# A change to a kernel

A Trainium2 kernel in raw Bass. Each change is traced through the code before it is run; then its result is given, and at the end why.

## The inputs

From the reference program:

~~~python
D_MODEL = 1024
BATCH = 1
SEQ = 512
DEPTH = 1
MEM_LEN = 256
N_ATT_HEADS = 8
ATT_HEAD_DIM = 64
ATT_WIDTH = N_ATT_HEADS * ATT_HEAD_DIM
N_RWKV_HEADS = 8
RWKV_HEAD_DIM = 64
RWKV_WIDTH = N_RWKV_HEADS * RWKV_HEAD_DIM
MIX_WIDTH = ATT_WIDTH + RWKV_WIDTH
MOBA_BLOCK = 256
MOBA_TOP_BLOCKS = 3
MOBA_Q_CHUNK = 16
DECAY_LORA = 64
ICLR_LORA = 64
VRES_LORA = 32
GATE_LORA = 128
RWKV_GN_EPS = 64e-5
N_MEM_HEADS = 4
MEM_HEAD_DIM = D_MODEL // N_MEM_HEADS
N_EXPERTS = 32
N_EXPERT_GROUPS = 8
EXPERTS_PER_GROUP = N_EXPERTS // N_EXPERT_GROUPS
TOP_K = 2
D_EXPERT = 512
MOE_ROW_BLOCK = 128
LN_EPS = 1e-5
RMS_EPS = 1e-6
NEG_INF = -1e30
DEEPNORM_ALPHA = (2 * DEPTH) ** 0.25
DEEPNORM_BETA = (8 * DEPTH) ** -0.25
SHIFT_COLS = 3 * RWKV_WIDTH + DECAY_LORA + ICLR_LORA + GATE_LORA
IN_COLS = 3 * ATT_WIDTH + SHIFT_COLS
RWKV_SPLITS = (RWKV_WIDTH, 2 * RWKV_WIDTH, 3 * RWKV_WIDTH, 3 * RWKV_WIDTH + DECAY_LORA, 3 * RWKV_WIDTH + DECAY_LORA + ICLR_LORA)
~~~

The reference program's inputs, by name, type and shape:

~~~text
x: float32 [1, 512, 1024]
mem: float32 [1, 256, 1024]
w_in: float32 [1, 1024, 3328]
w_in_vres: float32 [0, 1024, 32]
mu_shift: float32 [1, 1792]
mu_vres: float32 [0, 32]
w0: float32 [1, 512]
w_decay_up: float32 [1, 64, 512]
a0: float32 [1, 512]
w_iclr_up: float32 [1, 64, 512]
v0: float32 [0, 512]
w_vres_up: float32 [0, 32, 512]
w_gate_up: float32 [1, 128, 512]
k_k: float32 [1, 512]
k_a: float32 [1, 512]
r_k: float32 [1, 8, 64]
lnx_g: float32 [1, 512]
lnx_b: float32 [1, 512]
attn_out_g: float32 [1, 512]
w_out: float32 [1, 1024, 1024]
w_mem_q: float32 [1, 1024, 1024]
w_mem_kv: float32 [1, 1024, 2048]
w_mem_o: float32 [1, 1024, 1024]
w_router: float32 [1024, 32]
b_router: float32 [32]
w_exp_gate: float32 [1, 32, 1024, 512]
w_exp_up: float32 [1, 32, 1024, 512]
w_exp_down: float32 [1, 32, 512, 1024]
ln_g: float32 [1, 3, 1024]
ln_b: float32 [1, 3, 1024]
~~~

## The kernel

This version passes the check below. Parts that the changes do not touch are left out, as marked.

~~~python
from contextlib import ExitStack
import concourse.bass as bass
from concourse import mybir
ALU = mybir.AluOpType
ACT = mybir.ActivationFunctionType
F32 = mybir.dt.float32
I32 = mybir.dt.int32
U32 = mybir.dt.uint32
AX_X = mybir.AxisListType.X
P = 128
S = 512
D = 1024
KT = D // P
NT = S // P
# ... lines 15 to 24 left out
NE = 32
NGRP = 8
EPG = NE // NGRP
DE = 512
FT = DE // P
CAP = 64
WARM = 8
UNREAD = (26, 6, 8)
TOP_K = 2
# ... lines 34 to 49 left out
def hybrid_decoder_trunk(nc, x, x_t, mem_t, params, w_in, w_decay_up, w_iclr_up, w_gate_up, w_out, w_mem_q, w_mem_kv, w_mem_o, w_router,
                         b_router, w_exp_gate, w_exp_up, w_exp_down, ln_g, ln_b, out):
    ctx = ExitStack()
    with ctx:
        def sb(name, shape, dt=F32):
            return ctx.enter_context(nc.sbuf_tensor(name, shape, dt))
        def sem(name):
            return ctx.enter_context(nc.semaphore(name))
# ... lines 58 to 61 left out
        dve_step, act_step, pool_step = sem("dve_step"), sem("act_step"), sem("pool_step")
        steps = {"dve": 0, "act": 0, "pool": 0}
        def link(eng, ins):
            name, step = {id(nc.vector): ("dve", dve_step), id(nc.scalar): ("act", act_step),
                          id(nc.gpsimd): ("pool", pool_step)}[id(eng)]
            steps[name] += 1
            ins.then_inc(step, 1)
            eng.wait_ge(step, steps[name])
        tpair = ctx.enter_context(nc.psum_tensor("tpair", [P, 2, 512], F32))
        cpair = ctx.enter_context(nc.psum_tensor("cpair", [P, 2, 512], F32))
        bank = ([tpair[:, i, :] for i in range(2)] + [cpair[:, i, :] for i in range(2)]
                + [ctx.enter_context(nc.psum_tensor(f"bank{i}", [P, 512], F32)) for i in range(4, 8)])
        ident = sb("ident", [P, P])
        blkones = sb("blkones", [P, P])
# ... lines 76 to 101 left out
        half = [slice(0, 64), slice(64, 128)]
# ... lines 103 to 118 left out
        w_here = [sem(f"w_here{i}") for i in range(3)]
# ... lines 120 to 130 left out
        class Norm:
            def __init__(self, i):
                self.i = i
                self.here, self.added, self.var_done, self.rooted, self.centred, self.shifted = (
                    sem(f"ln{i}_{n}") for n in ("here", "added", "var_done", "rooted", "centred", "shifted"))
# ... lines 136 to 152 left out
            def root(self, act, t):
                act.wait_ge(self.var_done, t + 1)
                nc.scalar.activation(rstd[:, t:t + 1], rstd[:, t:t + 1], ACT.Sqrt).then_inc(self.rooted, 1)
# ... lines 156 to 162 left out
        x_back, wo_full, wo_read = sem("x_back"), sem("wo_full"), n1.added
        t1_full, t1_act, t1_dve = sem("t1_full"), sem("t1_act"), sem("t1_dve")
        x1T = arT
        A = ExitStack()
        with A:
# ... lines 168 to 181 left out
            with A1:
# ... lines 183 to 220 left out
                    return tile_of(vf, j) if kind == "V" else {"K": kf, "R": rf}[kind][:, j, :]
# ... lines 222 to 228 left out
                with nc.Block() as block:
# ... lines 230 to 326 left out
                    def _(act):
# ... lines 328 to 333 left out
                        for n, (kind, j) in enumerate(jobs):
# ... lines 335 to 369 left out
                            if kind == "nrm":
                                act.wait_ge(nrm_read, j + 1)
                                nc.scalar.activation(sq[:, j, :], sq[:, j, :], ACT.Sqrt).then_inc(rt_done, 1)
# ... lines 373 to 419 left out
                                nc.vector.scalar_tensor_tensor(d, chunked(z) if kind == "V" else z, cols[:, i:i + 1], d,
                                                               ALU.mult, ALU.add).then_inc(shifted, 1)
# ... lines 422 to 435 left out
            with A2:
# ... lines 437 to 552 left out
                with nc.Block() as block:
# ... lines 554 to 589 left out
                    def _(pe):
# ... lines 591 to 733 left out
                        def turned(m):
                            q, j = UNITS[m]
                            for hp in range(2):
                                job = ("turn", m, hp)
                                pe.wait_ge(p_norm, 2 * m + hp + 1)
                                quick_wait_room(pe, job)
                                for k in range(q + 1):
                                    last = nc.tensor.transpose(quick_bank(job)[:, k * P:(k + 1) * P],
                                                               pr[:, m % 2, hp, k * P:(k + 1) * P], ident[:, :])
                                last.then_inc(quick_done(job), 1)
# ... lines 744 to 811 left out
                        def tokens(t):
                            pe.wait_ge(n1.shifted, t + 1)
                            for hf in range(2):
                                job = ("x1T", t, hf)
                                quick_wait_room(pe, job)
                                for k in range(4):
                                    last = nc.tensor.transpose(quick_bank(job)[:, k * P:(k + 1) * P],
                                                               x1[:, t, 4 * hf + k:D:KT], ident[:, :])
                                last.then_inc(quick_done(job), 1)
# ... lines 821 to 873 left out
                    def _(act):
# ... lines 875 to 903 left out
                        def group_root(c):
                            act.wait_ge(gv_done, c + 1)
                            nc.scalar.activation(gv[:, c % 2, :], gv[:, c % 2, :], ACT.Sqrt).then_inc(gsq_done, 1)
# ... lines 907 to 917 left out
                        def turned(m):
                            q, j = UNITS[m]
                            for hp in range(2):
                                nk, job = (q + 1) * P, ("turn", m, hp)
                                quick_wait_full(act, job)
                                copy(prT[:, hp, 0:nk], quick_bank(job)[:, 0:nk]).then_inc(quick_free(job), 1)
# ... lines 924 to 932 left out
                        def heads_root(q):
                            act.wait_ge(ov_done, q + 1)
                            nc.scalar.activation(orm[:, :], orm[:, :], ACT.Sqrt).then_inc(osr_done, 1)
# ... lines 936 to 954 left out
                        def tokens(t):
                            for hf in range(2):
                                job = ("x1T", t, hf)
                                quick_wait_full(act, job)
                                copy(x1T[:, 4 * hf:4 * hf + 4, t * P:(t + 1) * P],
                                     quick_bank(job)[:, :].rearrange("p (k s) -> p k s", k=4)).then_inc(quick_free(job), 1)
# ... lines 961 to 1000 left out
                    def _(dve):
                        V = nc.vector
                        def masked(n):
                            dve.wait_ge(t_full, 7 * n + 1)
                            V.tensor_tensor(gg[:, n % 2, :, :, 1:5, :].rearrange("q h p k c -> q h p (k c)"),
                                            tpair[:, :, :].rearrange("q h (p c) -> q h p c", p=2),
                                            mask[:, :, :, :, :].rearrange("q p b a t -> q p (b a t)").unsqueeze(1)
                                            .to_broadcast([P, 2, 2, 4 * CH]), ALU.mult).then_inc(t_dve, 1)
                        def first_level(n):
                            dve.wait_ge(t_full, 7 * n + 2)
                            V.tensor_tensor(pcb[:, 0, :, :, :, :].rearrange("q g p s c -> q g (p s c)"),
                                            tpair[:, :, 0:384],
                                            base3[:, :, :, :].rearrange("q p s c -> q (p s c)").unsqueeze(1)
                                            .to_broadcast([P, 2, 384]), ALU.add).then_inc(t_dve, 1)
# ... lines 1015 to 1020 left out
                        def transition(n):
                            dve.wait_ge(a0_full, n + 1)
                            V.tensor_tensor(a0b[:, :, :, :].rearrange("q h p c -> q h (p c)"), tpair[:, :, 384:512],
                                            maskT[:, 0:2, :].rearrange("q a t -> q (a t)").unsqueeze(1)
                                            .to_broadcast([P, 2, 2 * CH]), ALU.mult).then_inc(a0_done, 1)
# ... lines 1026 to 1191 left out
        class Lists:
            KEPT = 905
            def __init__(self, flat):
                self.kept = flat[:, 0:self.KEPT]
                self.sel_rows = flat[:, 0:768].rearrange("p (k t f e) -> p k t f e", k=TOP_K, t=NT, f=3)
                self.caps, self.place, self.row_off = flat[:, 768:896], flat[:, 896:904], flat[:, 904:905]
                self.hit = flat[:, 1024:2048].rearrange("p (r c) -> p r c", c=2 * CAP)
                self.counts, self.thresholds = flat[:, 912:944], flat[:, 944:944 + S // CAP - 1]
                self.blk_f, self.most_f = flat[:, 952:952 + S // CAP - 1], flat[:, 960:961]
        more_i = sb("more_i", [P, 1], I32)
        lists_at = sb("lists", [P, SLOT // 2])
        ls = Lists(lists_at)
        stats = lists_at[:, 964:964 + 12 * NT].rearrange("p (t h i) -> p t h i", t=NT, h=2)
        kept_rows = nc.dram_tensor("kept_rows", (P, Lists.KEPT), F32, kind="Internal").ap()
        lists_out, lists_back, asked = sem("lists_out"), sem("lists_back"), sem("asked")
        tabs = sb("tabs", [P, NE, 4], I32)
        hits_done, tab_full, tabs_done = sem("hits_done"), sem("tab_full"), sem("tabs_done")
        place_down, tokens_known = sem("place_down"), sem("tokens_known")
        xg_here = [sem(f"xg_here{s}") for s in range(2)]
        xgt = sb("xgt", [P, 2, D])
        xg, xrow = xgt[:, 0, :], xgt[:, 1, :].rearrange("p (b c) -> p b c", b=2)
# ... lines 1213 to 1218 left out
        def token_columns(pe, ls, blk):
            for k in range(TOP_K):
                pe.wait_ge(hits_done, blk * TOP_K + (k + 1))
                for t in range(NT):
                    last = nc.tensor.matmul(bank[6][0:CAP, 0:NE], ls.hit[:, k * NT + t, 0:CAP], ls.sel_rows[:, k, t, 0, :],
                                            start=(k == 0 and t == 0), stop=(k == TOP_K - 1 and t == NT - 1))
            last.then_inc(tab_full, 1)
        def row_and_gate_columns(pe, ls):
            for k in range(TOP_K):
                for t in range(NT):
                    last = nc.tensor.matmul(bank[7][:, 0:2 * NE], ls.hit[:, k * NT + t, :],
# ... lines 1230 to 1239 stand in the diff
                                    ALU.mult)
            nc.vector.tensor_copy(tabs[:, :, 2].bitcast(F32), bank[7][:, NE:2 * NE]).then_inc(tabs_done, 1)
        HALF = SLOT // 2
        LAST = NE - 1
# ... lines 1244 to 1252 left out
        place_in = [sem(f"place_in{i}") for i in range(NPL)]
# ... lines 1254 to 1264 left out
        def piece(e, i, h):
            return places[number[e, i, h] % NPL]
# ... lines 1267 to 1272 left out
        with B:
# ... lines 1274 to 1276 left out
            qm_full, qm_read = sem("qm_full"), sem("qm_read")
# ... lines 1278 to 1284 left out
            ms_full, ms_max, mp_done, mp_norm = sem("ms_full"), sem("ms_max"), sem("mp_done"), sem("mp_norm")
            mpt_full, mpt_read, mo_full, mo_read = sem("mpt_full"), sem("mpt_read"), sem("mo_full"), sem("mo_read")
            mu_ = [(h, t) for h in range(MH) for t in range(NT)]
            turned = ((bank[2], bank[3]), (bank[4], bank[7]))
# ... lines 1289 to 1303 left out
            oh = sB("oh", [P, 3, NT, NE])
# ... lines 1305 to 1313 left out
            mo2_full = sem("mo2_full")
            route_consts = sem("route_consts")
            router_here, xs_out = sem("router_here"), sem("xs_out")
            t2_full, t2_act, t2_dve = sem("t2_full"), sem("t2_act"), sem("t2_dve")
            lg_full, lg_read, lt_full, aff_done = sem("lg_full"), sem("lg_read"), sem("lt_full"), sem("aff_done")
            oh_both, gates_done = sem("oh_both"), sem("gates_done")
            oh_done, rk_full, ids_done = sem("oh_done"), sem("rk_full"), sem("ids_done")
            flat = "p a b -> p (a b)"
        PE_LAST = (LAST - 1, LAST)
        extra = sb("extra", [P, HALF])
        places += [extra[:, :], lists_at[:, :]]
        halfp, gatec, eps, nmean = blkones[:, 0:2], blkones[:, 2:3], blkones[:, 3:4], blkones[:, 4:4 + NT]
        coefc = blkones[:, 10:11]
        tokc, rowc = blkones[:, 8:9].bitcast(I32), blkones[:, 9:10].bitcast(I32)
        total = blkones[:, 16:16 + 3 * NT].rearrange("p (t i) -> p t i", t=NT)
        xgT = sb("xgT", [P, KT, CAP])
        hs = sb("hs", [P, DE])
        hb, sil = hs[0:CAP, :], hs[CAP:P, :]
        hT = sb("hT", [P, 2, FT, CAP])
        ye = sb("ye", [P, 2, DE])
        comb = ye[:, :, :].rearrange("p a (t c) -> p a t c", t=NT)
# ... lines 1335 to 1341 stand in the diff
        sil_done, h_done = sem("sil_done"), sem("h_done")
        ht_full, ht_read, y_scaled = sem("ht_full"), sem("ht_read"), sem("y_scaled")
        comb_done, comb_full, comb_read = sem("comb_done"), sem("comb_full"), sem("comb_read")
        y_read, acc_full = [sem(f"y_read{i}") for i in range(NT)], sem("acc_full")
        mean_done, square_done, rows_sum = sem("mean_done"), sem("square_done"), sem("rows_sum")
        out_done = sem("out_done")
        f_end, f_cols, f_x, f_out = sem("f_end"), sem("f_cols"), sem("f_x"), sem("f_out")
        f_w = [sem(f"f_w{i}") for i in range(3)]
        f_t, f_xt, f_gu, f_sil, f_h = sem("f_t"), sem("f_xt"), sem("f_gu"), sem("f_sil"), sem("f_h")
        f_ht, f_hr, f_y, f_ys, f_xr = sem("f_ht"), sem("f_hr"), sem("f_y"), sem("f_ys"), sem("f_xr")
        both = (0, 1)
# ... lines 1353 to 1365 stand in the diff
        def down_read(eng, e):
            eng.wait_ge(w_read, read_at[e, DN, 1])
        def rows_out(eng):
            for s in range(2):
                eng.wait_ge(y_out[s], 16 * (LAST - 1) // 2)
        def further_blocks(eng, before, body):
            n = eng.value_load(more_i[0:1, 0:1], min_val=0, max_val=S // CAP - 1)
# ... lines 1373 to 1379 left out
        with nc.Block() as block:
            @block.sync
            def _(sp):
                def memory():
# ... lines 1384 to 1386 left out
                        load_piece(sp, n)
                    load_group(sp, GMO + 1, (qm_full, 4))
# ... lines 1389 to 1394 stand in the diff
                    sp.dma_start(wr[:, :, :], w_router.rearrange("(p k) n -> p k n", k=KT)).then_inc(router_here, 16)
                    sp.dma_start(brb[:, :], b_router.rearrange("(a n) -> a n", a=1).to_broadcast([P, NE]))\
# ... lines 1397 to 1422 left out
                def experts():
# ... lines 1424 to 1428 left out
                    sp.dma_start(kept_rows[:, :], ls.kept).then_inc(lists_out, 16)
# ... lines 1430 to 1434 left out
                    for n in range(NPL, len(stream)):
                        e, i, h = stream[n - NPL]
                        sp.wait_ge(w_read, read_at[e, DN if i == 2 else GU, h])
                        piece_here(sp, n - 4)
                        load_piece(sp, n)
                    def before():
                        down_read(sp, LAST - 2)
                        sp.dma_start(ls2.kept, kept_rows[:, :]).then_inc(lists_back, 16)
                    def body(blk):
                        with sp.Fori(0, NE) as e:
                            sp.wait_ge(f_end, turn_of(blk, e))
                            for i in range(3):
                                for h in range(2):
                                    sp.dma_start(further_piece(i, h), expert_w[i][e][:, h * HALF:(h + 1) * HALF])\
# ... lines 1449 to 1455 stand in the diff
                        if t == 2:
                            for h, src in enumerate((ln_g, ln_b)):
                                sp.dma_start(ln3[:, h, :], src[0, 2:3, :].to_broadcast([P, D])).then_inc(n3.here, 16)
                        sp.dma_start(yb[t], y_v[t * P:(t + 1) * P, :, :]).then_inc(y_read[t], 16)
                    for t in range(NT):
                        sp.wait_ge(n3.shifted, t + 1)
                        sp.dma_start(out[0, t * P:(t + 1) * P, :], ob[t]).then_inc(out_done, 16)
                    sp.wait_ge(out_done, 16 * NT)
                memory()
                routing()
                experts()
# ... lines 1467 to 1472 stand in the diff
                                         channel_multiplier=2, allow_small_or_imprecise_dtypes=True))
                    link(pool, pool.iota(ls.caps[:, :], pattern=[[0, 2], [1, CAP]], base=0, channel_multiplier=0,
                                         allow_small_or_imprecise_dtypes=True))
                    link(pool, pool.memset(ls.row_off[0:CAP, :], 2.0 * OFF))
                    link(pool, pool.memset(ls.row_off[CAP:P, :], 2.0 * OFF + 1.0))
                    link(pool, pool.tensor_tensor(ident4[:, :], ident[:, 0:NE], ident[:, NE:2 * NE], ALU.add))
                    link(pool, pool.tensor_tensor(ident4[:, :], ident4[:, :], ident[:, 2 * NE:3 * NE], ALU.add))
# ... lines 1480 to 1495 left out
                    pool.tensor_tensor(ls.sel_rows[:, :, :, 1, :], oh[:, 0:TOP_K, :, :],
                                       rowv[:, :, :].unsqueeze(3).to_broadcast(wide), ALU.mult).then_inc(ids_done, 1)
# ... lines 1498 to 1504 left out
                    pool.tensor_tensor(blkones[:, 15:16], blkones[:, 14:15], blkones[:, 14:15], ALU.add).then_inc(asked, 1)
                def experts():
# ... lines 1507 to 1509 left out
                    zero_i, one_f = halfp[:, 0:1].bitcast(I32), halfp[:, 1:2]
# ... lines 1511 to 1517 left out
                    def scatter(idx, src):
                        return pool.indirect_dma_start(y_rows[:, :], bass.IndirectOffsetOnAxis(idx.bitcast(U32), 0),
                                                       src, None, bounds_check=below(TOP_K * S * 2), oob_is_err=False)
                    def rows_in(e):
                        pool.wait_ge(xgt_full, e - 1)
                        pool.wait_ge(x_done, 2 * (e - 1))
                        gather(xg[half[e % 2], :], tabs[0:CAP, e, 0:1]).then_inc(xg_here[e % 2], 16)
                    gather(xg[half[1], :], tabs[0:CAP, 1, 0:1]).then_inc(xg_here[1], 16)
                    pool.wait_ge(tabs_done, 1)
# ... lines 1527 to 1532 stand in the diff
                        scatter(tabs[:, e, 1:2], ye[:, e % 2, :]).then_inc(y_out[e % 2], 16)
                    def before():
                        pool.wait_ge(xgt_full, LAST - 1)
                        pool.wait_ge(set_done, 2)
                        rows_out(pool)
                    def body(blk):
                        with pool.Fori(0, NE) as e:
# ... lines 1540 to 1550 stand in the diff
                            pool.wait_ge(f_ys, g)
                            scatter(rowc[:, :], ye[:, 0, :]).then_inc(f_out, 16)
# ... lines 1553 to 1561 stand in the diff
            def _(pe):
                def product(h):
                    pe.wait_ge(mpt_read, 2 * h + 2)
# ... lines 1565 to 1578 left out
                def memory():
                    def tokens(t):
                        pe.wait_ge(n1.shifted, t + 1)
                        for hf in range(2):
                            for k in range(4):
                                c = 4 * hf + k
                                last = nc.tensor.transpose(bank[2 * t + hf][:, k * P:(k + 1) * P],
                                                           x1[:, t, c:D:KT], ident[:, :])
                            last.then_inc(t1_full, 1)
# ... lines 1588 to 1643 left out
                def routing():
                    def tokens(t):
                        pe.wait_ge(n2.shifted, t + 1)
                        for hf in range(2):
                            for k in range(4):
                                c = 4 * hf + k
                                last = nc.tensor.transpose(bank[2 * t + hf][:, k * P:(k + 1) * P],
                                                           x1[:, t, c:D:KT], ident[:, :])
                            last.then_inc(t2_full, 1)
# ... lines 1653 to 1713 left out
                def experts():
# ... lines 1715 to 1718 left out
                    def turned_tokens(src, rows):
                        for k in range(KT):
                            last = turn(bank[0][:, k * CAP:(k + 1) * CAP], src[rows, k:D:KT], rows, k == 0)
                        return last
                    def turned_hidden():
# ... lines 1724 to 1734 stand in the diff
                    def down_terms(b, ht, w, h):
                        for j in range(FT // 2):
                            k = h * FT // 2 + j
                            for m in both:
                                o = j * D + m * 512
                                last = nc.tensor.matmul(bank[b][m * CAP:(m + 1) * CAP, :], ht[:, k, :],
                                                        w(2, h)[:, o:o + 512], start=(k == 0), stop=(k == FT - 1))
                        return last
                    def tokens(e):
                        pe.wait_ge(xg_here[e % 2], 16 * (e // 2 + 1))
                        turned_tokens(xg, half[e % 2]).then_inc(xgt_full, 1)
                    def gate_up(e, h):
# ... lines 1747 to 1753 stand in the diff
                    def down(e):
                        pe.wait_ge(ht_read, e + 1)
                        if e and e < LAST:
                            pe.wait_ge(y_scaled, e)
                        for h in range(2):
                            piece_here(pe, number[e, 2, h])
                            down_terms(5 if e < LAST else 0, hT[:, e % 2, :, :], lambda i, h: piece(e, i, h), h)\
                                .then_inc(w_read, 1)
                    def tables_turned():
                        pe.wait_ge(comb_done, 1)
                        for a in range(2):
                            for t in range(NT):
                                last = nc.tensor.transpose(bank[6 + a][:, t * P:(t + 1) * P], comb[:, a, t, :], ident[:, :])
                        last.then_inc(comb_full, 1)
                    tokens(0)
                    for e in range(LAST - 1):
                        gate_up(e, 0)
# ... lines 1771 to 1782 stand in the diff
                        with pe.Fori(0, NE) as e:
                            g = turn_of(blk, e)
                            pe.wait_ge(f_x, g * 16)
                            turned_tokens(xf, half[0]).then_inc(f_t, 1)
# ... lines 1787 to 1794 stand in the diff
                            pe.wait_ge(f_w[2], g * 32)
                            down_terms(5, hT[:, 0, :, :], further_piece, 0)
# ... lines 1797 to 1812 stand in the diff
                        else:
                            pe.wait_ge(rows_sum, t)
                        for hf in range(2):
                            for k in range(TOP_K if t == 2 else 1):
# ... lines 1817 to 1820 left out
                    def combined(t, a, alone):
                        for hf in range(2):
                            c = slice(hf * CAP, (hf + 1) * CAP)
                            last = nc.tensor.matmul(bank[acc[t][hf]][:, :], combT[c, a, t * P:(t + 1) * P],
                                                    ye[c, a, :], start=(a == 0), stop=(a == 1 and alone))
                        return last
                    pe.wait_ge(comb_read, 2)
# ... lines 1828 to 1833 stand in the diff
                    for t in (2, 3):
                        combined(t, 0, False)
# ... lines 1836 to 1842 left out
            def _(act):
                def memory():
                    def tokens(b):
                        t, hf = divmod(b, 2)
                        act.wait_ge(t1_full, b - 3)
                        nc.scalar.activation(x1T[:, 4 * hf:4 * hf + 4, t * P:(t + 1) * P],
                                             bank[b][:, :].rearrange("p (k s) -> p k s", k=4),
                                             ACT.Copy).then_inc(t1_act, 1)
# ... lines 1851 to 1859 left out
                    def query(n):
                        act.wait_ge(qm_full, n + 1)
                        nc.scalar.activation(qmT[:, q_order[n], :], bank[q_order[n]][:, :], ACT.Copy).then_inc(qm_read, 1)
                    for n in range(5):
                        query(n)
                    for n in range(len(mu_) + 3):
# ... lines 1866 to 1875 left out
                        if n >= NT + 2 and (n - NT - 2) % NT == 0:
                            h = (n - NT - 2) // NT
                            for m in range(MT):
# ... lines 1879 to 1881 left out
                                nc.scalar.activation(pmT[:, h % 2, m, :], turned[h % 2][m][:, :], ACT.Copy)\
# ... lines 1883 to 1885 left out
                    out(MH - 1)
                def routing():
# ... lines 1888 to 1893 stand in the diff
                    for t in range(NT - 1):
                        n2.root(act, t)
                        if t == 2:
                            tokens(0)
                            tokens(1)
# ... lines 1899 to 1904 left out
                    nc.scalar.activation(lg[:, 0:(NT - 1) * P], bank[0][:, 0:(NT - 1) * P], ACT.Copy).then_inc(lg_read, 1)
                    tokens(2 * (NT - 1))
                    act.wait_ge(lt_full, 1)
                    nc.scalar.activation(sa[:, 1, 0:NT - 1, :].rearrange("p t e -> p (t e)"),
                                         bank[1][:, 0:(NT - 1) * NE], ACT.Sigmoid).then_inc(aff_done, 1)
                    act.wait_ge(lt_full, 2)
                    nc.scalar.activation(sa[:, 1, NT - 1, :], bank[3][:, (NT - 1) * NE:P],
                                         ACT.Sigmoid).then_inc(aff_done, 1)
# ... lines 1913 to 1919 stand in the diff
                        nc.scalar.activation(sil, bank[1 + e % 3][0:CAP, :], ACT.Silu).then_inc(sil_done, 1)
                    def first_rows(e):
                        if e >= 2:
                            act.wait_ge(y_scaled, e - 1)
# ... lines 1924 to 1934 stand in the diff
                    for e in range(LAST - 1):
                        silu(e)
                        if e == 0:
# ... lines 1938 to 1974 stand in the diff
                                act.wait_ge(acc_full, 2 * t + hf - 1)
                                nc.scalar.activation(x3[t][:, hf * 512:(hf + 1) * 512], bank[acc[t][hf]][:, :], ACT.Copy,
                                                     accum_out=total[:, t, hf:hf + 1]).then_inc(copied, 1)
                        act.wait_ge(mean_done, t + 1)
                        nc.scalar.activation(spare[:, t % 2, :], x3[t], ACT.Square, bias=nmean[:, t:t + 1],
# ... lines 1980 to 1987 left out
            def _(dve):
# ... lines 1989 to 2009 left out
                def routing():
# ... lines 2011 to 2064 left out
                    for k, done in ((2, oh_done), (0, oh_both), (1, oh_both)):
                        V.tensor_tensor(oh[:, k, :, :].rearrange("p t (g i) -> p t g i", i=EPG),
                                        gsel.unsqueeze(3).to_broadcast(g4),
# ... lines 2068 to 2073 stand in the diff
                                              .to_broadcast(wide), ALU.mult))
                    link(dve, V.tensor_reduce(ls.place[:, :], ohr[:, :, :, :].rearrange("p k t e -> p (k t) e"), AX_X,
                                              ALU.add))
                    slots_of(dve, ls)
                    link(dve, V.tensor_tensor(w4[:, :, :, :].rearrange("p k t i -> p k (t i)"),
# ... lines 2079 to 2085 stand in the diff
                    link(dve, V.reciprocal(wsel[:, 2, :], wsel[:, 2, :]))
                    link(dve, V.tensor_tensor(wsel[:, 0:TOP_K, :], wsel[:, 0:TOP_K, :], wsel[:, 2, :].unsqueeze(1)
                                              .to_broadcast([P, TOP_K, NT]), ALU.mult))
                    V.tensor_tensor(ls.sel_rows[:, :, :, 2, :], oh[:, 0:TOP_K, :, :],
                                    wsel[:, 0:TOP_K, :].unsqueeze(3).to_broadcast(wide), ALU.mult).then_inc(gates_done, 1)
                    dve.wait_ge(rk_full, 2)
                    link(dve, V.tensor_reduce(ls.counts[:, :], bank[5][:, 0:P].rearrange("p (t e) -> p e t", t=NT), AX_X,
                                              ALU.add))
                    link(dve, V.tensor_reduce(ls.most_f[:, :], ls.counts[:, :], AX_X, ALU.max))
                    link(dve, V.tensor_scalar(ls.blk_f[:, :], ls.thresholds[:, :], ls.most_f[:, 0:1], None, ALU.is_lt))
# ... lines 2096 to 2112 stand in the diff
                    def hidden(e):
                        dve.wait_ge(sil_done, e + 1)
                        V.tensor_tensor(hb, bank[1 + e % 3][CAP:P, :], sil, ALU.mult).then_inc(h_done, 1)
                    def turned(e):
                        dve.wait_ge(ht_full, e + 1)
                        V.tensor_copy(hT[:, e % 2, :, :].rearrange("p k c -> p (k c)"), bank[4][:, 0:FT * CAP])\
                            .then_inc(ht_read, 1)
                    def out_rows(e):
                        dve.wait_ge(x_done, 2 * (e + 1))
                        if e >= 2:
                            dve.wait_ge(y_out[e % 2], 16 * (e // 2))
# ... lines 2124 to 2130 stand in the diff
                        turned(e)
                        out_rows(e)
                    def before():
                        dve.wait_ge(lists_back, 16)
                        rows_out(dve)
                        for e in PE_LAST:
                            dve.wait_ge(xg_here[e % 2], 16 * (e // 2 + 1))
                        dve.wait_ge(y_scaled, LAST - 1)
                    def body(blk):
                        dve.wait_ge(f_end, turn_of(blk, 0))
# ... lines 2141 to 2148 stand in the diff
                            V.tensor_tensor(hb, bank[1][CAP:P, :], sil, ALU.mult).then_inc(f_h, 1)
                            dve.wait_ge(f_ht, g)
                            V.tensor_copy(hT[:, 0, :, :].rearrange("p k c -> p (k c)"), bank[4][:, 0:FT * CAP])\
                                .then_inc(f_hr, 1)
# ... lines 2153 to 2164 stand in the diff
                    def summed(t):
                        if t < 2:
                            dve.wait_ge(rows_sum, t + 1)
# ... lines 2168 to 2223 left out
~~~

## The check

Each version is built for the chip and then run in the instruction-level simulator with its race detector on. The run must end, and the outputs must be finite and agree with the reference within bounds. A version can fail by a data race, a semaphore race, a deadlock, NaN or inf, wrong values, a read of memory that it has not written, or a refusal by the build. The simulator fills memory that was never written with NaN and refuses most reads of bytes that still belong to an earlier tile.

## Change 1, to the kernel above

~~~diff
--- before.py
+++ after.py
@@ -1230,10 +1230,10 @@
                                             ls.sel_rows[:, k, t, 1:3, :].rearrange("p f e -> p (f e)"),
                                             start=(k == 0 and t == 0), stop=(k == TOP_K - 1 and t == NT - 1))
             last.then_inc(tab_full, 1)
-        def tokens_read(dve, n):
+        def tokens_read(dve, tabs, n):
             dve.wait_ge(tab_full, 2 * n - 1)
             nc.vector.tensor_scalar(tabs[0:CAP, :, 0], bank[6][0:CAP, 0:NE], float(OFF), None, ALU.add).then_inc(tokens_known, 1)
-        def rows_and_gates_read(dve, ls, n):
+        def rows_and_gates_read(dve, tabs, ls, n):
             dve.wait_ge(tab_full, 2 * n)
             nc.vector.tensor_scalar(tabs[:, :, 1], bank[7][:, 0:NE], ls.row_off[:, 0:1], None, ALU.add)
             nc.vector.tensor_scalar(tabs[:, :, 3].bitcast(F32), bank[7][:, 0:NE], 2.0 * S - 2.0 * OFF, ALPHA, ALU.is_lt,
@@ -1335,7 +1335,9 @@
         combT = sb("combT", [P, 2, S])
         y_rows = nc.dram_tensor("y_rows", (TOP_K * S * 2, D // 2), F32, kind="Internal").ap()
         n3 = Norm(2)
-        set_done, late_out = sem("set_done"), sem("late_out")
+        set_done = sem("set_done")
+        zero_here, rows_cleared = sem("zero_here"), sem("rows_cleared")
+        last_oh = blkones[:, 32:32 + 2 * TOP_K * NT].rearrange("p (k t a) -> p k t a", k=TOP_K, t=NT)
         x_done, copied = sem("x_done"), sem("copied")
         y_out = [sem(f"y_out{s}") for s in range(2)]
         xgt_full, xgt_read, w_read = sem("xgt_full"), sem("xgt_read"), sem("w_read")
@@ -1353,13 +1355,16 @@
         y_v = y_rows.rearrange("(k t h) c -> t k (h c)", k=TOP_K, h=2)
         free = [places[n % NPL] for n in range(len(stream) - NPL, len(stream) - 12)]
         yb = [free[t].rearrange("p (k d) -> p k d", k=TOP_K) for t in range(NT)]
-        ob = [free[NT + t // 2][:, (t % 2) * D:(t % 2 + 1) * D] for t in range(NT)]
-        ln3 = free[6].rearrange("p (h d) -> p h d", h=2)
-        spare = free[7].rearrange("p (b d) -> p b d", b=2)
+        xgT_last = free[4][:, 0:KT * CAP].rearrange("p (k c) -> p k c", k=KT)
+        xgT2 = free[4][:, 512:512 + KT * CAP].rearrange("p (k c) -> p k c", k=KT)
+        xrow2, tabs2 = free[4][:, 1024:1536], free[4][:, 1536:1536 + 4 * NE].bitcast(I32).rearrange("p (e f) -> p e f", f=4)
+        ob = [free[5 + t // 2][:, (t % 2) * D:(t % 2 + 1) * D] for t in range(NT)]
+        ln3 = free[9].rearrange("p (h d) -> p h d", h=2)
+        spare = free[10].rearrange("p (b d) -> p b d", b=2)
         x3 = [yb[t][:, 0, :] for t in range(NT)]
-        further_piece = lambda i, h: free[2 * i + h]
-        xf = free[6][:, 0:D]
-        ls2 = Lists(free[8])
+        further_piece = lambda i, h: free[(0, 1, 2, 3, 5, 6)[2 * i + h]]
+        ls2 = Lists(free[7])
+        xf = free[8][:, 0:D]
         acc = ((6, 7), (3, 1), (2, 4), (5, 0))
         def gu_read(eng, e):
             eng.wait_ge(w_read, read_at[e, GU, 1])
@@ -1389,6 +1394,10 @@
                     sp.wait_ge(qm_full, 8)
                     load_piece(sp, 6)
                     load_piece(sp, 7)
+                    sp.wait_ge(zero_here, 1)
+                    sp.dma_start(y_rows.rearrange("(r p) c -> p r c", p=P),
+                                 xgt[:, 0, 0:512].unsqueeze(1).to_broadcast([P, 2 * TOP_K * S // P, D // 2]))\
+                        .then_inc(rows_cleared, 16)
                 def routing():
                     sp.wait_ge(n1.shifted, NT)
                     n2.load(sp)
@@ -1449,7 +1458,6 @@
                                         .then_inc(f_w[i], 16)
                     more = further_blocks(sp, before, body)
                     rows_out(sp)
-                    sp.wait_ge(late_out, 32)
                     down_read(sp, LAST - 2)
                     sp.wait_ge(f_end, more * NE + 1)
                     for t in range(NT):
@@ -1467,6 +1475,8 @@
             @block.gpsimd
             def _(pool):
                 def routing():
+                    pool.memset(xgt[:, 0, 0:512], 0.0).then_inc(zero_here, 1)
+                    pool.wait_ge(zero_here, 1)
                     link(pool, pool.iota(tokv[:, :], pattern=[[P, NT]], base=-OFF, channel_multiplier=1,
                                          allow_small_or_imprecise_dtypes=True))
                     link(pool, pool.iota(rowv[:, :, :], pattern=[[2 * S, TOP_K], [2 * P, NT]], base=-2 * OFF,
@@ -1527,6 +1537,7 @@
                     pool.memset(eps[:, :], LN_EPS).then_inc(set_done, 1)
                     pool.memset(halfp[:, 0:1], 0.0).then_inc(f_end, 1)
                     pool.memset(halfp[:, 1:2], 1.0).then_inc(set_done, 1)
+                    pool.wait_ge(rows_cleared, 16)
                     for e in range(LAST - 1):
                         rows_in(e + 2)
                         pool.wait_ge(y_scaled, e + 1)
@@ -1540,11 +1551,11 @@
                             g = turn_of(blk, e)
                             pool.wait_ge(f_end, g)
                             pool.wait_ge(tabs_done, blk + 1)
-                            pool.tensor_tensor(tokc[0:CAP, :], tabs[0:CAP, e, 0:1], zero_i[0:CAP, :], ALU.add).then_inc(f_cols, 1)
-                            pool.tensor_tensor(rowc[:, :], tabs[:, e, 1:2], zero_i, ALU.add).then_inc(f_cols, 1)
-                            pool.tensor_tensor(gatec[:, :], tabs[:, e, 2:3].bitcast(F32), one_f, ALU.mult)\
+                            pool.tensor_tensor(tokc[0:CAP, :], tabs2[0:CAP, e, 0:1], zero_i[0:CAP, :], ALU.add).then_inc(f_cols, 1)
+                            pool.tensor_tensor(rowc[:, :], tabs2[:, e, 1:2], zero_i, ALU.add).then_inc(f_cols, 1)
+                            pool.tensor_tensor(gatec[:, :], tabs2[:, e, 2:3].bitcast(F32), one_f, ALU.mult)\
                                 .then_inc(f_cols, 1)
-                            pool.tensor_tensor(coefc[:, :], tabs[:, e, 3:4].bitcast(F32), one_f, ALU.mult)\
+                            pool.tensor_tensor(coefc[:, :], tabs2[:, e, 3:4].bitcast(F32), one_f, ALU.mult)\
                                 .then_inc(f_cols, 1)
                             pool.wait_ge(f_cols, g * 4)
                             gather(xf[half[0], :], tokc[0:CAP, :]).then_inc(f_x, 16)
@@ -1553,9 +1564,6 @@
                             pool.wait_ge(f_out, g * 16)
                             pool.tensor_tensor(gatec[:, :], one_f, one_f, ALU.mult).then_inc(f_end, 1)
                     further_blocks(pool, before, body)
-                    for e in PE_LAST:
-                        pool.wait_ge(x_done, 2 * (e + 1))
-                        scatter(tabs[:, e, 1:2], xrow[:, e % 2, :]).then_inc(late_out, 16)
                 routing()
                 experts()
             @block.tensor
@@ -1724,11 +1732,11 @@
                         for k in range(FT):
                             last = turn(bank[4][:, k * CAP:(k + 1) * CAP], hb[:, k:DE:FT], half[0], k == 0)
                         return last
-                    def gate_up_terms(b, w, h):
+                    def gate_up_terms(b, xt, w, h):
                         for j in range(KT // 2):
                             k = h * KT // 2 + j
                             for m in both:
-                                last = nc.tensor.matmul(bank[b][m * CAP:(m + 1) * CAP, :], xgT[:, k, :],
+                                last = nc.tensor.matmul(bank[b][m * CAP:(m + 1) * CAP, :], xt[:, k, :],
                                                         w(m, h)[:, j * DE:(j + 1) * DE],
                                                         start=(k == 0), stop=(k == KT - 1))
                         return last
@@ -1747,7 +1755,7 @@
                         pe.wait_ge(xgt_read, e + 1)
                         for i in range(2):
                             piece_here(pe, number[e, i, h])
-                        gate_up_terms(1 + e % 3, lambda i, h: piece(e, i, h), h).then_inc(w_read, 1)
+                        gate_up_terms(1 + e % 3, xgT if e < LAST else xgT_last, lambda i, h: piece(e, i, h), h).then_inc(w_read, 1)
                     def hidden(e):
                         pe.wait_ge(h_done, e + 1)
                         turned_hidden().then_inc(ht_full, 1)
@@ -1771,12 +1779,14 @@
                         gate_up(e, 1)
                         if e == 0:
                             tables_turned()
-                        if e + 1 < LAST - 1:
-                            tokens(e + 1)
+                        tokens(e + 1)
                         hidden(e)
                         down(e)
+                    pe.wait_ge(xgt_read, LAST)
+                    tokens(LAST)
                     def before():
                         pe.wait_ge(y_scaled, LAST - 1)
+                        pe.wait_ge(xgt_read, NE)
                     def body(blk):
                         token_columns(pe, ls2, blk)
                         row_and_gate_columns(pe, ls2)
@@ -1787,8 +1797,8 @@
                             pe.wait_ge(f_xt, g)
                             pe.wait_ge(f_w[0], g * 32)
                             pe.wait_ge(f_w[1], g * 32)
-                            gate_up_terms(1, further_piece, 0)
-                            gate_up_terms(1, further_piece, 1).then_inc(f_gu, 1)
+                            gate_up_terms(1, xgT2, further_piece, 0)
+                            gate_up_terms(1, xgT2, further_piece, 1).then_inc(f_gu, 1)
                             pe.wait_ge(f_h, g)
                             turned_hidden().then_inc(f_ht, 1)
                             pe.wait_ge(f_hr, g)
@@ -1797,16 +1807,13 @@
                             down_terms(5, hT[:, 0, :, :], further_piece, 1).then_inc(f_y, 1)
                     further_blocks(pe, before, body)
                     e, f = PE_LAST
-                    tokens(e)
                     gate_up(e, 0)
                     gate_up(e, 1)
-                    tokens(f)
                     gate_up(f, 0)
                     hidden(e)
                     gate_up(f, 1)
                     down(e)
                     hidden(f)
-                    down(f)
                     def rows(t):
                         if t == 2:
                             pe.wait_ge(y_read[t], 16)
@@ -1828,6 +1835,7 @@
                     pe.wait_ge(y_scaled, LAST)
                     combined(0, 0, True)
                     combined(1, 0, True)
+                    down(f)
                     pe.wait_ge(y_scaled, NE)
                     combined(0, 1, True).then_inc(acc_full, 1)
                     combined(1, 1, True).then_inc(acc_full, 1)
@@ -1888,6 +1896,8 @@
                     def tokens(b):
                         t, hf = divmod(b, 2)
                         act.wait_ge(t2_full, b + 1)
+                        if b == 1:
+                            act.wait_ge(rows_cleared, 16)
                         nc.scalar.activation(x2T[hf][:, :, t * P:(t + 1) * P],
                                              bank[b][:, :].rearrange("p (k s) -> p k s", k=4),
                                              ACT.Copy).then_inc(t2_act, 1)
@@ -1913,7 +1923,10 @@
                 def experts():
                     def tokens(e):
                         act.wait_ge(xgt_full, e + 1)
-                        nc.scalar.activation(xgT[:, :, :].rearrange("p k c -> p (k c)"), bank[0][:, :], ACT.Copy)\
+                        if e == LAST:
+                            down_read(act, LAST - 3)
+                        to = xgT if e < LAST else xgT_last
+                        nc.scalar.activation(to[:, :, :].rearrange("p k c -> p (k c)"), bank[0][:, :], ACT.Copy)\
                             .then_inc(xgt_read, 1)
                     def silu(e):
                         gu_read(act, e)
@@ -1924,11 +1937,6 @@
                         for h in range(2):
                             nc.scalar.activation(xrow[half[h], e % 2, :], xg[half[e % 2], h * 512:(h + 1) * 512], ACT.Copy,
                                                  scale=tabs[half[e % 2], e, 3:4].bitcast(F32)).then_inc(x_done, 1)
-                    def unscaled(e):
-                        act.wait_ge(y_out[e % 2], 16 * (LAST - 1) // 2)
-                        down_read(act, e)
-                        nc.scalar.activation(ye[:, e % 2, :], bank[5 if e < LAST else 0][:, :], ACT.Copy)\
-                            .then_inc(y_scaled, 1)
                     act.wait_ge(tabs_done, 1)
                     tokens(0)
                     first_rows(0)
@@ -1938,37 +1946,31 @@
                             act.wait_ge(comb_full, 1)
                             for a in range(2):
                                 nc.scalar.activation(combT[:, a, :], bank[6 + a][:, :], ACT.Copy).then_inc(comb_read, 1)
-                        if e + 1 < LAST - 1:
-                            tokens(e + 1)
-                            first_rows(e + 1)
+                        tokens(e + 1)
+                        first_rows(e + 1)
+                    tokens(LAST)
+                    first_rows(LAST)
                     def before():
                         act.wait_ge(y_scaled, LAST - 1)
                     def body(blk):
                         with act.Fori(0, NE) as e:
                             g = turn_of(blk, e)
                             act.wait_ge(f_t, g)
-                            nc.scalar.activation(xgT[:, :, :].rearrange("p k c -> p (k c)"), bank[0][:, :], ACT.Copy)\
+                            nc.scalar.activation(xgT2[:, :, :].rearrange("p k c -> p (k c)"), bank[0][:, :], ACT.Copy)\
                                 .then_inc(f_xt, 1)
                             act.wait_ge(f_cols, g * 4)
                             for h in range(2):
-                                nc.scalar.activation(xrow[half[h], 0, :], xf[half[0], h * 512:(h + 1) * 512], ACT.Copy,
+                                nc.scalar.activation(xrow2[half[h], :], xf[half[0], h * 512:(h + 1) * 512], ACT.Copy,
                                                      scale=coefc[half[0], :]).then_inc(f_xr, 1)
                             act.wait_ge(f_gu, g)
                             nc.scalar.activation(sil, bank[1][0:CAP, :], ACT.Silu).then_inc(f_sil, 1)
                     more = further_blocks(act, before, body)
                     act.wait_ge(f_end, more * NE + 1)
                     e, f = PE_LAST
-                    tokens(e)
-                    first_rows(e)
-                    gu_read(act, e)
-                    tokens(f)
-                    first_rows(f)
                     silu(e)
                     silu(f)
                     act.wait_ge(set_done, 1)
                     nc.scalar.activation(nmean[:, 0:1], eps[:, :], ACT.Sqrt)
-                    unscaled(e)
-                    unscaled(f)
                     for t in range(NT):
                         if t >= 2:
                             for hf in range(2):
@@ -2068,6 +2070,7 @@
                                         oh4[:, k, :, :].unsqueeze(2).to_broadcast(g4), ALU.mult).then_inc(done, 1)
                     wide = [P, TOP_K, NT, NE]
                     dve.wait_ge(oh_both, 2)
+                    link(dve, V.tensor_copy(last_oh[:, :, :, :], oh[:, 0:TOP_K, :, LAST - 1:NE]))
                     dve.wait_ge(rk_full, 1)
                     link(dve, V.tensor_tensor(ohr[:, :, :, :], oh[:, 0:TOP_K, :, :],
                                               bank[4][:, 0:P].rearrange("p (t e) -> p t e", t=NT).unsqueeze(1)
@@ -2079,7 +2082,7 @@
                                               oh4[:, 0:TOP_K, :, :].rearrange("p k t i -> p k (t i)"),
                                               sa4[:, 1, :, :].rearrange("p t i -> p (t i)").unsqueeze(1)
                                               .to_broadcast([P, TOP_K, NT * EPG]), ALU.mult))
-                    tokens_read(dve, 1)
+                    tokens_read(dve, tabs, 1)
                     link(dve, V.tensor_reduce(wsel[:, 0:TOP_K, :].rearrange("p k t -> p (k t)"),
                                               w4[:, :, :, :].rearrange("p k t i -> p (k t) i"), AX_X, ALU.add))
                     link(dve, V.tensor_tensor(wsel[:, 2, :], wsel[:, 0, :], wsel[:, 1, :], ALU.add))
@@ -2096,17 +2099,16 @@
                     link(dve, V.tensor_reduce(ls.most_f[:, :], ls.blk_f[:, :], AX_X, ALU.add))
                     link(dve, V.tensor_copy(more_i[:, :], ls.most_f[:, :]))
                     def combination(a):
-                        e = PE_LAST[a]
                         for t in range(NT):
-                            link(dve, V.tensor_scalar(comb[:, a, t, :], ls.hit[:, t, :], ls.sel_rows[:, 0, t, 2, e:e + 1], None,
+                            link(dve, V.tensor_scalar(comb[:, a, t, :], ls.hit[:, t, :], last_oh[:, 0, t, a:a + 1], None,
                                                       ALU.mult))
                             last = V.scalar_tensor_tensor(comb[:, a, t, :], ls.hit[:, NT + t, :],
-                                                          ls.sel_rows[:, 1, t, 2, e:e + 1], comb[:, a, t, :], ALU.mult, ALU.add)
+                                                          last_oh[:, 1, t, a:a + 1], comb[:, a, t, :], ALU.mult, ALU.add)
                         return last
                     dve.wait_ge(ids_done, 2)
                     dve.wait_ge(gates_done, 1)
                     combination(0)
-                    rows_and_gates_read(dve, ls, 1)
+                    rows_and_gates_read(dve, tabs, ls, 1)
                     combination(1).then_inc(comb_done, 1)
                 def experts():
                     V = nc.vector
@@ -2124,7 +2126,7 @@
                         if e == 0:
                             dve.wait_ge(comb_full, 1)
                         down_read(dve, e)
-                        V.scalar_tensor_tensor(ye[:, e % 2, :], bank[5][:, :], tabs[:, e, 2:3].bitcast(F32), xrow[:, e % 2, :],
+                        V.scalar_tensor_tensor(ye[:, e % 2, :], bank[5 if e < LAST else 0][:, :], tabs[:, e, 2:3].bitcast(F32), xrow[:, e % 2, :],
                                                ALU.mult, ALU.add).then_inc(y_scaled, 1)
                     for e in range(LAST - 1):
                         hidden(e)
@@ -2141,8 +2143,8 @@
                         V.tensor_scalar(ls2.place[:, :], ls2.place[:, :], -float(CAP), None, ALU.add).then_inc(place_down, 1)
                         dve.wait_ge(place_down, blk)
                         slots_of(dve, ls2)
-                        tokens_read(dve, blk + 1)
-                        rows_and_gates_read(dve, ls2, blk + 1)
+                        tokens_read(dve, tabs2, blk + 1)
+                        rows_and_gates_read(dve, tabs2, ls2, blk + 1)
                         with dve.Fori(0, NE) as e:
                             g = turn_of(blk, e)
                             dve.wait_ge(f_sil, g)
@@ -2153,12 +2155,16 @@
                             dve.wait_ge(f_xr, g * 2)
                             dve.wait_ge(f_cols, g * 4)
                             dve.wait_ge(f_y, g)
-                            V.scalar_tensor_tensor(ye[:, 0, :], bank[5][:, :], gatec[:, :], xrow[:, 0, :], ALU.mult, ALU.add)\
+                            V.scalar_tensor_tensor(ye[:, 0, :], bank[5][:, :], gatec[:, :], xrow2, ALU.mult, ALU.add)\
                                 .then_inc(f_ys, 1)
                     further_blocks(dve, before, body)
-                    for e in PE_LAST:
-                        hidden(e)
-                        turned(e)
+                    e, f = PE_LAST
+                    hidden(e)
+                    turned(e)
+                    hidden(f)
+                    out_rows(e)
+                    turned(f)
+                    out_rows(f)
                     def rows(t):
                         dve.wait_ge(y_read[t], 16)
                         V.tensor_tensor(x3[t], yb[t][:, 0, :], yb[t][:, 1, :], ALU.add).then_inc(rows_sum, 1)
~~~

### Trace

1. The hunks, in order.
- `tokens_read` and `rows_and_gates_read` take `tabs` as an argument.
- `late_out` goes. `zero_here`, `rows_cleared` and `last_oh` (blkones columns 32:48) arrive.
- The `free` places are renumbered: `xgT_last`, `xgT2`, `xrow2` and `tabs2` in `free[4]`, `ob` in 5 and 6, `ls2` in 7, `xf` in 8, `ln3` in 9, `spare` in 10.
- SP zero-fills `y_rows` from `xgt[:, 0, 0:512]`, and its `late_out` wait goes.
- Pool memsets that source, waits for `rows_cleared` before scatters, reads `tabs2` in the body, and loses the late scatters.
- PE: `gate_up_terms` takes the operand; `tokens(30)` and `tokens(31)` move before the further blocks; `down(f)` moves behind `combined(1, 0, True)`.
- ACT: a wait at `b == 1`; tokens and first rows of 30 and 31 are early; `unscaled` is removed with its two `y_scaled` increments.
- DVE: copies `last_oh`, combines with 0/1 weights, and `out_rows` runs for 30 and 31, bank 0 for 31.

2. Zero fill. 2048 rows of 512 split into p=128, r=16; the source broadcasts to [P, 16, 512], so shapes agree. SP waits `zero_here` 1, which the Pool memset raises. Pool waits `rows_cleared` 16 before its scatters, and SP reads `y_rows` after `rows_out`, hence after the fill. Is the source overwritten early? ACT waits at `b == 1`, so `x2T[1]` seems to lie in `xgt`. Any other writer of `x2T` and the declaration are left out; nothing printed shows a clash.

3. Places. `free` ends 12 pieces before the stream's end. Index 10 needs NPL of at least 23; NPL is left out. If NPL is 23 and each expert has six consecutive pieces, `free[0..4]` belong to expert 28 and `free[5..10]` to 29. That matches `down_read(act, LAST - 3)` before `xgT_last` is written. Columns 0:512, 512:1024, 1024:1536 and 1536:1664 are disjoint. `further_piece` uses 0,1,2,3,5,6, clear of 4, 7 and 8.

4. `last_oh` has 2*2*4*2/2 = 16 columns (k=2, t=4, a=2), 32:48, past `total`, which ends at 28. Source columns 30:32 of `oh` are waited for by `oh_both` 2, and the copy is linked. Its use as a [P,1] fp32 scalar is legal.

5. Expert loop. At e=0 PE runs `tokens(1)` after gate-up; ACT copies it after `gu_read(0)`. At e=15, `tokens(16)` waits `xg_here[0]` 16*9=144, the ninth even gather. At e=29, `tokens(30)` waits 256, the sixteenth even gather. PE then waits `xgt_read` 31 and puts expert 31 in bank 0. ACT copies 31 to `xgT_last`, leaving 30 in `xgT`. `first_rows(30)` needs `y_scaled` 29 and `first_rows(31)` needs 30; both come from the DVE main loop. No cycle.

6. Further blocks. They use `xgT2`, `xrow2` and `tabs2`, so operands and gates of 30 and 31 survive. PE waits `xgt_read` 32 before bank 0 is reused. `ye[:, 0, :]` is rewritten by `out_rows(30)` only after `hidden(30)`, whose `sil_done` 31 follows ACT's wait on `f_end`, which follows `f_out`. Closed.

7. Tail deadlock question. PE: gate_up(30), gate_up(31,0), hidden(30), gate_up(31,1), down(30), hidden(31). DVE: hidden(30), turned(30), hidden(31), out_rows(30), turned(31), out_rows(31). `silu(31)` waits for gate_up(31,1), which follows `h_done` 31, so `sil` is safe. `y_scaled` 31 releases `combined(0, 0)`; `down(f)` gets `ht_read` 32 from turned(31); out_rows(31) gives 32. `x_done` reaches 64 and `y_out` 240 each. It advances. The `w_read` order is unchanged.

8. Values. For 30 and 31 `ye` is now gate times product plus the residual row, chosen by 0/1 weights, and their first-block rows in `y_rows` are zero. The sum is the old one. Down 31 goes to bank 0 while groups stand open in banks 6, 7, 3 and 1; by the Trainium skill's PSUM page, `first_mm` clears only its own bank.

9. The waits and increments lost with `unscaled`. ACT now ends as `silu(e)`, `silu(f)`, `act.wait_ge(set_done, 1)`, `nc.scalar.activation(nmean[:, 0:1], eps[:, :], ACT.Sqrt)`, then the loop. The Sqrt writes `nmean` column 0 and carries no increment. Before, `unscaled(e)` and `unscaled(f)` stood behind it on the same FIFO and raised `y_scaled` to 31 and 32. PE waited for both before `acc_full`, so the mean of token tile 0 came after that write.

10. What orders it now? `y_scaled` 31 and 32 come from DVE's `out_rows`, which need `x_done`, `y_out` and `w_read`. The last ACT increment they depend on is `sil_done` 32 from `silu(f)`, issued before the Sqrt. For t=0 the loop skips the `copied` branch, and its next line is `act.wait_ge(mean_done, t + 1)`, then Square with `bias=nmean[:, t:t + 1]`. So ACT raises nothing between the Sqrt and its wait for mean 0.

11. Is column 0 really written elsewhere? The writer is in left-out lines, but Square needs the negative mean there and the Sqrt leaves sqrt(eps), so another engine must write it before `mean_done` 1. That writer's chain (rows_sum, acc_full, y_scaled) never passes the Sqrt. ACT's wait orders the later read only, not the Sqrt write against the mean write. In time the Sqrt would usually land first, since down 31 and the combinations intervene, but no semaphore says so. The Trainium skill's overview calls unsynchronised access by independent engines a real hazard.

12. Weighing. The fill, the places and the operand swaps close as far as printed, with NPL and the `x2T` writers unseen. The removed `y_scaled` increments were the only edge from the Sqrt's write of `nmean[:, 0:1]` to the mean's write of the same bytes. This holds on every schedule and the race detector is on. The values would likely be right, so the forecast is a data race between ACT and the mean's writer.

Verdict before the run: it fails with a data race (chance of passing: 17 in 100).

### Result

The version failed with a data race.

~~~text
RaceCondition: Single-core race (core 0)
WRITE(blkones) without proper synchronization with prior op WRITE(blkones) which is Activation instruction #456, but this WRITE is only synchronized with Activation instructions through #455.
Prior Instruction I-7795 : ACT Activation wait:S[set_done]>=1 out=[dt.float32@blkones_set+4:[[128, 128], [1, 1]]] in=[dt.float32@blkones_set+3:[[128, 128], [1, 1]], 0, 1, 0] func=ActivationFunctionType.Sqrt 
Current Instruction I-8497 : DVE TensorScalarPtr wait:S[ln2_added]>=2 out=[dt.float32@blkones_set+4:[[128, 128], [1, 1]]] in=[dt.float32@blkones_set+16:[[128, 128], [1, 1]], dt.float32@blkones_set+17:[[128, 128], [1, 1]], -0.0009765625] op0=AluOpType.add reverse0=False op1=AluOpType.mult reverse1=False apply_transpose=False is_tensor_scalar_addr=False is_scalar_tensor_tensor=False is_tensor_tensor_scan=False negate_second_output=False  update:S[mean_done]++1
~~~

## Trying a fix

Steps 9 to 11 found it: I-7795, Activation #456, is the Sqrt into `nmean[:, 0:1]` (`blkones` column 4); I-8497 is DVE's mean write, synchronized only through #455. The Sqrt needs its own increment, and DVE a wait on it before the sums; `sil_done`, raised only by ACT, can carry both.

~~~diff
--- before.py
+++ after.py
@@ -1971,5 +1971,5 @@
                     silu(f)
                     act.wait_ge(set_done, 1)
-                    nc.scalar.activation(nmean[:, 0:1], eps[:, :], ACT.Sqrt)
+                    nc.scalar.activation(nmean[:, 0:1], eps[:, :], ACT.Sqrt).then_inc(sil_done, 1)
                     for t in range(NT):
                         if t >= 2:
@@ -2166,4 +2166,5 @@
                     turned(f)
                     out_rows(f)
+                    dve.wait_ge(sil_done, NE + 1)
                     def rows(t):
                         dve.wait_ge(y_read[t], 16)
~~~

The silu calls raise `sil_done` to 32 and the Sqrt makes it 33, so the DVE wait covers exactly that write, and the later mean write inherits the order. The Sqrt waits only for `set_done` and earlier ACT work, so no cycle forms. The extra increment follows the 32 on the same engine, and no semaphore is added. The remaining risk is a fault in the tail after the first mean, which the stopped run may have hidden. Chance of passing: 86 in 100.

The patched version passed the check.

The run confirms that ordering the Sqrt before the mean clears the race, and that nothing behind it fails; the patched version was not run on a chip. The patch cures the fault and keeps all of change 1. It gives up one overlap: DVE waits before the row sums, though only the write of mean 0 needs it. The wait could stand later, just before that write, whose line is left out.

## Why change 1 failed

The deciding rule is in the message: the later write must be synchronized with the earlier one. Before the change, `unscaled(e)` and `unscaled(f)` stood behind the Sqrt on ACT's FIFO, and PE waited for their `y_scaled` increments before `acc_full`.

The Trainium skill's overview page calls unsynchronised concurrent access a real hazard. A late Sqrt on a chip would leave sqrt(eps) where the negative mean of token tile 0 belongs. Down 31 and the combinations lie between, so that is improbable in time; not run.

The trace in hindsight. Steps 9 and 10 decided it: the lost `y_scaled` increments, and `sil_done` 32 as the last ACT increment before the Sqrt.

The recounts agree: 16 columns in 32:48, 144 and 256 for `xg_here[0]`, 64 for `x_done`, 240 for `y_out`. `free[10]` needs NPL of at least 23.

Step 11 inferred the mean's writer from left-out lines. The message confirms it: DVE, factor -0.0009765625, update of `mean_done`. Steps 2 and 3 left open the other users of `x2T` and the value of NPL. The patched version keeps both as they are, so the check has no objection there; it does not show NPL's value.

To carry over. When a change moves a semaphore's increments from one engine to another, look for earlier reads and writes on the old engine that only those increments ordered for other engines. Check whether another engine later writes bytes that they touched, or reads bytes that they wrote.
